# A change to a kernel

A Trainium2 kernel in Tile for eight cores. Each change is traced through the code before it is run; then its result is given, and at the end why.

## The inputs

From the reference program:

~~~python
D_MODEL = 1024
BATCH = 1
SEQ = 1024
DEPTH = 1
HEAD_DIM = 64
SWA_HEADS = 8
SWA_KV_HEADS = 2
SWA_WINDOW = 128
DSA_HEADS = 8
DSA_KV_RANK = 128
IDX_HEADS = 8
IDX_DIM = 64
IDX_TOPK_MAX = 256
DSA_QBLOCK = 128
REL_BUCKETS = 32
REL_MAX_DIST = 128
N_SELF_HEADS = SWA_HEADS + DSA_HEADS
MEM_LEN = 256
MEM_HEADS = 4
MEM_HEAD_DIM = D_MODEL // MEM_HEADS
D_FF = 4 * D_MODEL
DN_ALPHA = (2.0 * DEPTH) ** 0.25
DN_BETA = (8.0 * DEPTH) ** -0.25
LN_EPS = 1e-5
NEG_INF = -1e30
IN_SPLITS = (SWA_HEADS * HEAD_DIM,
             SWA_KV_HEADS * HEAD_DIM,
             SWA_KV_HEADS * HEAD_DIM,
             DSA_HEADS * HEAD_DIM,
             DSA_KV_RANK,
             IDX_HEADS * IDX_DIM,
             IDX_DIM,
             IDX_HEADS)
D_IN = sum(IN_SPLITS)
MIX_WIDTH = (SWA_HEADS + DSA_HEADS) * HEAD_DIM
kernel_name = "hybrid_swa_sink_dsa_deepnorm_block"
~~~

The reference program's inputs, by name, type and shape, before any split over the cores:

~~~text
x: bfloat16 [1, 1024, 1024]
mem: bfloat16 [1, 256, 1024]
ln_emb_g: bfloat16 [1024]
ln_emb_b: bfloat16 [1024]
w_in: bfloat16 [1, 1024, 1992]
b_in: bfloat16 [1, 1992]
swa_sinks: bfloat16 [1, 8]
dsa_kv_norm_g: bfloat16 [1, 128]
dsa_w_uk: bfloat16 [1, 8, 128, 64]
dsa_w_uv: bfloat16 [1, 8, 128, 64]
idx_k_ln_g: bfloat16 [1, 64]
idx_k_ln_b: bfloat16 [1, 64]
rel_bias: bfloat16 [32, 16]
w_o: bfloat16 [1, 1024, 1024]
b_o: bfloat16 [1, 1024]
ln1_g: bfloat16 [1, 1024]
ln1_b: bfloat16 [1, 1024]
xa_wq: bfloat16 [1, 1024, 1024]
xa_bq: bfloat16 [1, 1024]
xa_wkv: bfloat16 [1, 1024, 2048]
xa_bkv: bfloat16 [1, 2048]
xa_wo: bfloat16 [1, 1024, 1024]
xa_bo: bfloat16 [1, 1024]
ln2_g: bfloat16 [1, 1024]
ln2_b: bfloat16 [1, 1024]
w_up: bfloat16 [1, 1024, 4096]
b_up: bfloat16 [1, 4096]
w_down: bfloat16 [1, 4096, 1024]
b_down: bfloat16 [1, 1024]
ln3_g: bfloat16 [1, 1024]
ln3_b: bfloat16 [1, 1024]
~~~

## The kernel

This version passes the check below. Parts that the changes do not touch are left out, as marked.

~~~python
import math
import numpy as np
import ml_dtypes
import concourse.bass as bass
from concourse import mybir
BF = mybir.dt.bfloat16
F32 = mybir.dt.float32
AF = mybir.ActivationFunctionType
ALU = mybir.AluOpType
AX = mybir.AxisListType
NBF = ml_dtypes.bfloat16
T, D, W, DFF = 1024, 1024, 128, 4096
EPS = 1e-5
NEG = -1e30
ALPHA = 2.0 ** 0.25
RG = [list(range(8))]
TOPK = 256
WIN = 0.5 / 512
C_QA, C_KA, C_VA, C_QB, C_CB, C_IQ, C_IK = 0, 512, 640, 768, 1280, 1408, 1920
def input_shard_spec():
    four = ("core_a", "core_b")
    return {
        "mem": (None, "hbm", None),
        "xa_wq": (None, None, four),
        "xa_bq": (None, four),
        "xa_wo": (None, four, None),
    }
def _bucket(dist):
    n = np.maximum(dist, 0)
    nf = np.maximum(n, 1).astype(np.float32)
    large = 16 + (np.log(nf / np.float32(16)) / np.float32(math.log(8.0)) * np.float32(16)).astype(np.int32)
    return np.where(n < 16, n, np.minimum(large, 31))
def _tables():
    eye = np.eye(128, dtype=np.float32)
# ... lines 35 to 37 left out
    E = np.zeros((128, 8, 8, 16), np.float32)
    for i in range(8):
        for j in range(16):
            E[16 * i + j, i, :, j] = 1
    J16 = (q[:, None] % 16 == np.arange(16)[None]).astype(np.float32)
    G = (q[:, None] // 16 == np.arange(8)[None]).astype(np.float32)
    ident = eye.astype(NBF)
    stat = np.concatenate([a_hi * eye, a_lo * eye, E.reshape(128, 1024), J16, G], axis=1).astype(NBF)
    per = np.zeros((8, 128, 1024 + 256 + 1024), np.float32)
    key = (128 * np.arange(8)[:, None, None] + np.arange(8)[None, :, None] + 8 * np.arange(16)[None, None, :]).reshape(-1)
    s = key[:256]
    for r in range(8):
        OH = np.zeros((4, 32, 4, 256), np.float32)
# ... lines 51 to 54 left out
        per[r, :, 0:1024] = OH.reshape(128, 1024)
        rel = (r + 8 * (q % 16))[:, None] + 128 - s[None]
        per[r, :, 1024:1280] = np.where((rel >= 0) & (rel < W), 0, NEG)
        t = 8 * q + r
        per[r, :, 1280:2304] = np.where(key[None] <= t[:, None], 0, NEG)
    bis = np.zeros((128, 18, 2), np.float32)
    for m, N in enumerate((8, 9)):
        for n in range(N):
            h = 0.25 * 0.5 ** n
            bis[:, 9 * m + n] = (-h / 2, h / 2) if n < N - 1 else (-h - WIN * (m == 0), -WIN * (m == 0))
    return ident, stat, per.astype(NBF).reshape(8 * 128, 2304), bis.reshape(128, 36)
def kernel(tc, ins, outs):
    nc = tc.nc
# ... lines 68 to 72 left out
    d_bis = nc.inline_tensor(t_bis, name="c_bis")
    mm = nc.tensor.matmul
    dma = nc.sync.dma_start
    def gate(after, inst):
        tc.add_manual_dep(inst.ins, after.ins.name, mybir.DependencyInfo(mybir.DependencyClass.Sync, mybir.DependencyReason.DATA), reason="gate")
    def after(anchor, inst):
        tc.add_manual_dep(inst.ins, anchor.ins.name, mybir.DependencyInfo(mybir.DependencyClass.NoSync, mybir.DependencyReason.DATA), reason="order")
    import contextlib
    with contextlib.ExitStack() as es:
        per_ = es.enter_context(tc.sbuf_pool(name="persist", bufs=1))
        sm = es.enter_context(tc.sbuf_pool(name="small", bufs=2))
        ps = es.enter_context(tc.psum_pool(name="ps", bufs=1))
        def bank(name, dt=F32):
            return ps.tile([128, 512 if dt == F32 else 1024], dt, name=name, tag="b", bufs=4)
        def wide(name):
            return ps.tile([128, 1024], F32, name=name, tag="w", bufs=2)
        ident = per_.tile([128, 128], BF, name="ident")
        stat = per_.tile([128, 1304], BF, name="stat")
        aI = [stat[:, 0:128], stat[:, 128:256]]
        E = stat[:, 256:1280]
        J16 = stat[:, 1280:1296]
        G8 = stat[:, 1296:1304]
        ones = per_.tile([128, 128], BF, name="ones")
        neghalf = per_.tile([128, 1], F32, name="neghalf")
        pcol = per_.tile([128, 96], F32, name="pcol")
        nc.vector.memset(ones[:], 1.0)
        nc.vector.memset(neghalf[:], -0.5)
        AB = per_.tile([128, 8, 2176], BF, name="AB")
        xT0 = per_.tile([128, 8, 128], BF, name="xT0", tag="xT", bufs=2)
        mixT = per_.tile([128, 8, 128], BF, name="mixT")
        big = es.enter_context(tc.sbuf_pool(name="big", bufs=1))
        place = {}
        class Zone:
            def __init__(self, start, size):
                self.at, self.end = start, start + size
            def tile(self, shape, dt, name, over=None):
                if over is not None:
                    place[name] = place[over[0]] + over[1]
                    return big.tile(shape, dt, name=name, offset=place[name])
                n = int(np.prod(shape[1:])) * (4 if dt == F32 else 2)
                n = (n + 31) // 32 * 32
                t = big.tile(shape, dt, name=name, offset=self.at)
                place[name] = self.at
                self.at += n
                assert self.at <= self.end, (name, self.at, self.end)
                return t
        ZA, ZB = 66048, 64 * 1024
        za, zb = Zone(0, ZA), Zone(ZA, ZB)
        zc_ = Zone(ZA + ZB, 16384)
        brow = zb.tile([1, 1992], BF, name="brow")
        wo_sb = zc_.tile([128, 8, 1024], BF, name="wo_sb")
        x_sb = za.tile([128, 1024], BF, name="x_sb")
        wi = za.tile([128, 8, 1992], BF, name="wi")
        wA = zb.tile([128, 8, 200], BF, name="wA")
        brA = zb.tile([1, 200], BF, name="brA")
        percore = zb.tile([128, 2304], BF, name="percore")
        OH, BM, CM = percore[:, 0:1024], percore[:, 1024:1280], percore[:, 1280:2304]
        bis = zb.tile([128, 36], F32, name="bis")
        prow = za.tile([96, 128], BF, name="prow")
        prow0 = za.tile([32, 128], BF, name="prow0")
        igb = za.tile([128, 2, 64], BF, name="igb")
        b3row = per_.tile([128, 1024], BF, name="b3row")
        qa_ = nc.scalar.dma_start
        qp = nc.gpsimd.dma_start
        def rows(q, tile, dst, src):
            n = src.shape[0] // 128
            q(out=tile[dst:dst + n, :], in_=src.rearrange("(k p) -> k p", p=128))
        dma(out=x_sb[:], in_=ins["x"][0].rearrange("(p r) d -> p r d", r=8)[:, bass.ds(pid, 1), :].rearrange("p o d -> p (o d)"))
        wv = ins["w_in"][0].rearrange("(k p) n -> p k n", p=128)
        def load_wi(c0, c1):
            dma(out=wi[:, :, c0:c1], in_=wv[:, :, c0:c1])
        IQ = zb.tile([128, 8, 128], BF, name="IQ")
        QA = zb.tile([128, 8, 128], BF, name="QA")
        Sel = zb.tile([128, 8 * 144], BF, name="Sel")
        relL = zb.tile([128, 2, 528], BF, name="relL")
        negt = zb.tile([128, 128], BF, name="negt")
        ABm = zb.tile([128, 2176], BF, name="ABm")
        wuv = zb.tile([128, 8, 128], BF, name="wuv")
# ... lines 151 to 157 left out
        qp(out=brA[:, 128:200], in_=ins["b_in"][:, C_IK:1992])
        qp(out=igb[:, 0, :], in_=ins["idx_k_ln_g"][:, :].to_broadcast([128, 64]))
        qp(out=igb[:, 1, :], in_=ins["idx_k_ln_b"][:, :].to_broadcast([128, 64]))
        qp(out=brow[:], in_=ins["b_in"][:, :])
        dma(out=wA[:, :, 0:128], in_=wv[:, :, C_CB:C_CB + 128])
        dma(out=wA[:, :, 128:200], in_=wv[:, :, C_IK:1992])
        load_wi(C_KA, C_KA + 256)
        load_wi(C_IQ, C_IQ + 512)
        dma(out=stat[:], in_=d_stat[:])
        dma(out=percore[:], in_=d_per[:, :].rearrange("(r p) n -> r p n", p=128)[bass.ds(pid, 1)].rearrange("o p n -> (o p) n"))
        qp(out=bis[:], in_=d_bis[:])
        load_wi(C_QB, C_QB + 512)
        wukin = za.tile([128, 8, 64], BF, name="wukin")
        rel4 = za.tile([128, 16], BF, name="rel4")
        sink_b = za.tile([128, 2], BF, name="sink_b")
        hd = nc.sync.snap(pid // 2)
        wkv = za.tile([128, 8, 2, 256], BF, name="wkv")
        wkvv = ins["xa_wkv"][0].rearrange("(k p) (t h d) -> t p k h d", p=128, t=2, h=4)
        bkv = za.tile([1, 2, 256], BF, name="bkv")
        mem_sb = za.tile([128, 1024], BF, name="mem_sb")
        wq_sb = za.tile([128, 8, 256], BF, name="wq_sb")
        xwo = za.tile([128, 2, 1024], BF, name="xwo")
        def mem_loads(after):
            first = []
            for t in range(2):
                first.append(dma(out=wkv[:, :, t, :], in_=wkvv[t][:, :, bass.ds(hd, 1), :].rearrange("p k o d -> p k (o d)")))
                dma(out=bkv[:, t, :], in_=ins["xa_bkv"][0].rearrange("(t h d) -> t h d", t=2, h=4)[t, bass.ds(hd, 1), :])
            gate(after, first[0])
            dma(out=mem_sb[:], in_=ins["mem"][0])
            dma(out=wq_sb[:], in_=ins["xa_wq"][0].rearrange("(k p) n -> p k n", p=128))
            dma(out=xwo[:], in_=ins["xa_wo"][0].rearrange("(k p) n -> p k n", p=128))
        def late_loads(after):
            gate(after, dma(out=wukin[:], in_=ins["dsa_w_uk"][0].rearrange("a c d -> c a d")))
            load_wi(C_QA, C_QA + 512)
            for jl in range(4):
                dma(out=rel4[32 * jl:32 * jl + 32, :], in_=ins["rel_bias"][:, :])
            dma(out=sink_b[:, 0:1], in_=ins["swa_sinks"][0].unsqueeze(1).unsqueeze(1).to_broadcast([8, 16, 1]))
            dma(out=sink_b[:, 1:2], in_=ins["rel_bias"][31, 8:16].unsqueeze(1).unsqueeze(1).to_broadcast([8, 16, 1]))
            rows(dma, prow, 64, ins["xa_bq"][0])
            for g in range(2):
                for t in range(2):
                    dma(out=wo_sb[64 * g:64 * g + 64, 4 * t:4 * t + 4, :],
                        in_=ins["w_o"][0, 512 * t + 256 * g:512 * t + 256 * g + 256, :].rearrange("(a d) n -> d a n", d=64))
            for g in range(2):
                dma(out=wuv[:, 4 * g:4 * g + 4, 64 * g:64 * g + 64], in_=ins["dsa_w_uv"][0, 4 * g:4 * g + 4].rearrange("a c d -> c a d"))
            rows(dma, prow, 0, ins["ln1_g"][0])
            rows(dma, prow, 8, ins["ln1_b"][0])
            rows(dma, prow, 16, ins["ln2_g"][0])
            rows(dma, prow, 24, ins["ln2_b"][0])
            rows(dma, prow, 32, ins["b_up"][0])
            for n, k in enumerate(("b_o", "xa_bo", "b_down")):
                dma(out=b3row[32 * n:32 * n + 1, :], in_=ins[k][:, :])
        def warm(n, anchor, src):
            wb = bank("wb")
            for _ in range(n):
                i_ = mm(wb[:], lhsT=ident[:], rhs=src, start=True, stop=True)
                if anchor is not None:
                    after(anchor, i_)
            return i_
        def stats_of(srcs, eps=EPS):
            st = sm.tile([128, len(srcs), 6], F32, name="st")
            for n, s_ in enumerate(srcs):
                nc.vector.bn_stats(st[:, n, :], s_)
            mv = sm.tile([128, 2], F32, name="mv")
            nc.vector.bn_aggr(mv[:], st[:])
            ve = sm.tile([128, 1], F32, name="ve")
            nc.vector.tensor_scalar(ve[:], mv[:, 1:2], eps, None, ALU.add)
            rs = sm.tile([128, 1], F32, name="rs")
            nc.gpsimd.tensor_tensor(rs[:], ve[:], neghalf[:], ALU.pow)
            return mv, rs
        def normalize_T(src, gcol, bcol, xT):
            mv, rs = stats_of([src[:, 0:512], src[:, 512:1024]])
            nm = sm.tile([128, 1], F32, name="nm")
            nc.vector.tensor_scalar(nm[:], mv[:, 0:1], rs[:], -1.0, ALU.mult, ALU.mult)
            z = sm.tile([128, 1024], BF, name="z", tag="pp", bufs=3)
            nc.vector.tensor_scalar(z[:, 0:512], src[:, 0:512], mv[:, 0:1], rs[:], ALU.subtract, ALU.mult)
            nc.scalar.activation(z[:, 512:1024], src[:, 512:1024], AF.Identity, bias=nm[:], scale=rs[:])
            pts = [bank("ptz", BF), bank("ptz", BF)]
            for k in range(8):
                lt = nc.tensor.transpose(pts[k // 4][:, (k % 4) * 128:(k % 4 + 1) * 128], z[:, k * 128:(k + 1) * 128], ident[:])
            for kk in range(4):
                for h in range(2):
# ... lines 240 to 245 left out
            return lt
        def residual_bias(y, xT, bias):
            for c in range(2):
                mm(y[:, c * 512:(c + 1) * 512], lhsT=ones[32 * bias:32 * bias + 1, :], rhs=b3row[32 * bias:32 * bias + 1, c * 512:(c + 1) * 512], start=True, stop=False)
            for k in range(8):
                for a in aI:
                    mm(y[:, k * 128:(k + 1) * 128], lhsT=xT[:, k, :], rhs=a, start=False, stop=False)
        identf = zb.tile([128, 128], F32, name="identf")
        nc.vector.tensor_copy(identf[:], ident[:])
        pc0 = zb.tile([128, 32], F32, name="pc0")
# ... lines 256 to 258 left out
        xL0 = zb.tile([128, 8, 128], BF, name="xL0")
        t32 = zb.tile([128, 8, 128], F32, name="t32")
        z32 = zb.tile([128, 1024], F32, name="z32")
        w0 = warm(8, None, x_sb[:, 0:512])
        mv, rs = stats_of([x_sb[:, 0:512], x_sb[:, 512:1024]])
        nm = sm.tile([128, 1], F32, name="nm")
# ... lines 265 to 289 left out
        mm(pa[:, 0:200], lhsT=ones[0:1, 0:128], rhs=brA[0:1, :], start=True, stop=False)
        for n, xx in enumerate(xs):
            for k in range(8):
                mm(pa[:, 0:200], lhsT=xx[:, k, :], rhs=wA[:, k, :], start=False, stop=(n == 1 and k == 7))
        zc = za.tile([128, 512], BF, name="zc")
        ik32 = za.tile([128, 2, 64], F32, name="ik32")
        mv, rs = stats_of([pa[:, 128:192]])
        nc.vector.scalar_tensor_tensor(ik32[:, 0, :], pa[:, 128:192], mv[:, 0:1], igb[:, 0, :], ALU.subtract, ALU.mult)
        nc.vector.scalar_tensor_tensor(ik32[:, 1, :], ik32[:, 0, :], rs[:], igb[:, 1, :], ALU.mult, ALU.add)
        ikv = ik32[:, 1, :].unsqueeze(1).to_broadcast([128, 2, 64])
        zk = zc[:, 0:256].rearrange("p (l t d) -> p l t d", l=2, t=2)
        nc.vector.tensor_copy(zk[:, 0], ikv)
        nc.vector.tensor_tensor(zk[:, 1], ikv, zk[:, 0], ALU.subtract)
        pz = bank("pz", BF)
        mine1 = za.tile([128, 256], BF, name="mine1")
        mine2 = za.tile([128, 3, 128], BF, name="mine2")
        nc.tensor.transpose(pz[:, 0:128], zc[:, 0:128], ident[:])
        nc.tensor.transpose(pz[:, 128:256], zc[:, 128:256], ident[:])
        m1 = nc.vector.tensor_copy(mine1[:], pz[:, 0:256])
        ev1 = zb.tile([128, 8, 256], BF, name="ev1")
        ev2 = zb.tile([128, 8, 384], BF, name="ev2")
        def allgather(dst, src):
            with tc.collective(replica_groups=RG, shared_outs=[dst], sems=1) as cc:
                (recv,) = cc.sems
                cc.remote_dma_broadcast_einops(dst, src, remote_sem=recv, repeat="R p f -> S p R f")
                cc.wait_inc(recv, 16, acquire=[dst])
        allgather(ev1[:], mine1[:])
        mem_loads(m1)
        sq = sm.tile([128, 128], F32, name="sq")
        ss = sm.tile([128, 1], F32, name="ss")
        nc.scalar.activation(sq[:], pa[:, 0:128], AF.Square, accum_out=ss[:])
        ve2 = sm.tile([128, 1], F32, name="ve2")
        nc.vector.tensor_scalar(ve2[:], ss[:], 1.0 / 128, EPS, ALU.mult, ALU.add)
        rs2 = sm.tile([128, 1], F32, name="rs2")
        nc.gpsimd.tensor_tensor(rs2[:], ve2[:], neghalf[:], ALU.pow)
        nc.scalar.activation(zc[:, 256:384], pa[:, 0:128], AF.Identity, scale=rs2[:])
        nc.tensor.transpose(pz[:, 256:384], zc[:, 256:384], ident[:])
        nc.scalar.mul(mine2[:, 0, :], pz[:, 256:384], pc0[:, 16:17])
        sgn = za.tile([128, 8], F32, name="sgn")
        aiw = za.tile([128, 8], F32, name="aiw")
        nc.vector.tensor_scalar(sgn[:], pa[:, 192:200], 0.0, 2.0, ALU.is_ge, ALU.mult)
        nc.vector.tensor_scalar(sgn[:], sgn[:], -1.0, None, ALU.add)
        nc.vector.tensor_tensor(aiw[:], pa[:, 192:200], sgn[:], ALU.mult)
        def proj_T(out, col):
            mm(out, lhsT=brow[0:1, col:col + 128], rhs=ones[0:1, 0:128], start=True, stop=False)
            for k in range(8):
                mm(out, lhsT=wi[:, k, col:col + 128], rhs=xT0[:, k, :], start=False, stop=k == 7)
        pk = bank("pk")
        proj_T(pk[:, 0:128], C_KA)
        proj_T(pk[:, 128:256], C_VA)
        m2 = nc.scalar.copy(mine2[:, 1:3, :], pk[:, 0:256].rearrange("p (t n) -> p t n", t=2))
        allgather(ev2[:], mine2[:].rearrange("p t n -> p (t n)"))
        late_loads(m2)
        def proj_heads(col):
            out = bank("pq")
            for a in range(4):
                o = out[:, a * 128:(a + 1) * 128]
                mm(o, lhsT=brow[0:1, col + a * 128:col + a * 128 + 128], rhs=ones[0:1, 0:128], start=True, stop=False)
                for k in range(8):
                    mm(o, lhsT=wi[:, k, col + a * 128:col + a * 128 + 128], rhs=xT0[:, k, :], start=False, stop=k == 7)
            return out
        def by_head(t):
            return t[:].rearrange("p i (h j) -> p h i j", j=16)
        pi = bank("pi")
        mm(pi[:], lhsT=ones[0:1, 0:128], rhs=brow[0:1, C_IQ:C_IQ + 512], start=True, stop=False)
        for n, xx in enumerate(xs):
            for k in range(8):
                mm(pi[:], lhsT=xx[:, k, :], rhs=wi[:, k, C_IQ:C_IQ + 512], start=False, stop=(n == 1 and k == 7))
        q32 = zb.tile([128, 8, 64], F32, name="q32")
        qhl = zb.tile([128, 8, 2, 64], BF, name="qhl")
        for hh in range(2):
            hs = slice(4 * hh, 4 * hh + 4)
            nc.vector.tensor_tensor(q32[:, hs], pi[:, 256 * hh:256 * hh + 256].rearrange("p (h d) -> p h d", d=64), aiw[:, hs].unsqueeze(2).to_broadcast([128, 4, 64]), ALU.mult)
            nc.vector.tensor_copy(qhl[:, hs, 0, :], q32[:, hs])
            nc.vector.tensor_tensor(qhl[:, hs, 1, :], q32[:, hs], qhl[:, hs, 0, :], ALU.subtract)
            pqt = bank("pqt", BF)
            for h in range(4):
                last_t = nc.tensor.transpose(pqt[:, h * 128:(h + 1) * 128], qhl[:, 4 * hh + h].rearrange("p l d -> p (l d)"), ident[:])
            nc.scalar.copy(by_head(IQ)[:, 4 * hh:4 * hh + 4], pqt[:, 0:512].rearrange("p (a i j) -> p a i j", a=4, j=16))
        Wq = za.tile([128, 8, 16], BF, name="Wq")
        nc.vector.tensor_tensor(Wq[:], sgn[:].unsqueeze(2).to_broadcast([128, 8, 16]), J16.unsqueeze(1).to_broadcast([128, 8, 16]), ALU.mult)
        pw = bank("pw")
        mm(pw[:, 0:8], lhsT=Wq[:].rearrange("p h j -> p (h j)"), rhs=G8, start=True, stop=True)
        iwT = za.tile([128, 8], F32, name="iwT")
        nc.vector.tensor_copy(iwT[:], pw[:, 0:8])
        nc.vector.tensor_tensor(Sel[:].rearrange("p (i x) -> p i x", x=144)[:, :, 0:16],
                                J16.unsqueeze(1).to_broadcast([128, 8, 16]), iwT[:].unsqueeze(2).to_broadcast([128, 8, 16]), ALU.mult)
        def keys(ev, off, k0, nk):
            v = ev.rearrange("p R f -> p R f")[:, :, off:off + 128].rearrange("p R (i j) -> p i R j", j=16)
            return v[:, k0:k0 + nk]
        sc_ps = wide("sc_ps")
        for c in range(2):
            after(last_t, mm(sc_ps[:, c * 512:(c + 1) * 512], lhsT=ident[:], rhs=CM[:, c * 512:(c + 1) * 512], start=True, stop=False))
        lo = sm.tile([128, 1], F32, name="lo")
        hi2 = sm.tile([128, 2], F32, name="hi2")
        for c in range(2):
            for i in range(4 * c, 8):
                nk = min(4, i + 1 - 4 * c)
                pd = bank("pd")
                m = nk * 128
                for l in range(2):
                    mm(pd[:, 0:m], lhsT=IQ[:, i, :], rhs=keys(ev1[:], 128 * l, 4 * c, nk), start=l == 0, stop=l == 1)
                R = sm.tile([128, 2, 512], BF, name="R", tag="pp", bufs=3)
                nc.scalar.activation(R[:, 0, 0:m], pd[:, 0:m], AF.Relu)
                nc.vector.scalar_tensor_tensor(R[:, 1, 0:m], pd[:, 0:m], 0.0, R[:, 0, 0:m], ALU.max, ALU.subtract)
                for l in range(2):
                    last_sc = mm(sc_ps[:, c * 512:c * 512 + m], lhsT=Sel[:, 128 * i:128 * i + 128], rhs=R[:, l, 0:m],
                       start=False, stop=(i == 7 and l == 1))
            if c == 0:
                nc.vector.tensor_reduce(lo[:], sc_ps[:, 0:256], AX.X, ALU.min)
                nc.vector.tensor_scalar(lo[:], lo[:], -1e29, None, ALU.max)
            nc.vector.tensor_reduce(hi2[:, c:c + 1], sc_ps[:, 512 * c:512 * c + 512], AX.X, ALU.max)
        rng = sm.tile([128, 1], F32, name="rng")
        nc.vector.tensor_scalar(rng[:], hi2[:, 0:1], hi2[:, 1:2], lo[:], ALU.max, ALU.subtract)
        inv = sm.tile([128, 1], F32, name="inv")
        nc.vector.tensor_scalar(rng[:], rng[:], 2.0, 1e-30, ALU.mult, ALU.max)
        nc.vector.reciprocal(inv[:], rng[:])
        nlo = sm.tile([128, 1], F32, name="nlo")
        nc.vector.tensor_scalar(nlo[:], lo[:], inv[:], -1.0, ALU.mult, ALU.mult)
        y1s = zb.tile([128, 1024], BF, name="y1s", over=("xL0", 0))
        nc.vector.tensor_scalar(y1s[:, 0:512], sc_ps[:, 0:512], inv[:], nlo[:], ALU.mult, ALU.add)
        nc.scalar.activation(y1s[:, 512:1024], sc_ps[:, 512:1024], AF.Identity, bias=nlo[:], scale=inv[:])
        sc = zb.tile([128, 1024], F32, name="sc", over=("z32", 0))
        nc.scalar.activation(sc[:], sc_ps[:], AF.Identity, bias=nlo[:], scale=inv[:])
        junk = zb.tile([128, 1024], BF, name="junk", over=("q32", 0))
        def bisect(y, m, n_iter):
            cand = 0.25
            for n in range(n_iter):
                cnt = sm.tile([128, 1], F32, name="cnt")
                nc.vector.tensor_scalar(junk[:], y[:], cand if n == 0 else cand[:], 0.5 - TOPK, ALU.is_ge, ALU.add, accum_out=cnt[:])
                pr = sm.tile([128, 2], F32, name="pr")
                tb = bis[:, 18 * m + 2 * n:18 * m + 2 * n + 2]
                nc.vector.tensor_scalar(pr[:], tb, cand if n == 0 else cand[:], None, ALU.add)
                cand = sm.tile([128, 1], F32, name="cand")
                nc.vector.tensor_scalar(cand[:], cnt[:], pr[:, 0:1], pr[:, 1:2], ALU.max, ALU.min)
            return cand
        base = bisect(y1s, 0, 8)
        y2s = zb.tile([128, 1024], BF, name="y2s", over=("qhl", 0))
        nc.vector.tensor_scalar(y2s[:], sc[:], base[:], 128.0, ALU.subtract, ALU.mult)
        thr = bisect(y2s, 1, 9)
        Mk = zb.tile([128, 1024], BF, name="Mk", over=("xL0", 0))
        nc.vector.tensor_scalar(Mk[:], y2s[:], thr[:], NEG, ALU.is_lt, ALU.mult)
        ppb = bank("ppb", BF)
        nc.tensor.transpose(ppb[:, 0:96], prow[:], ident[0:96, 0:96])
        nc.scalar.copy(pcol[:], ppb[:, 0:96])
        memT = za.tile([128, 8, 128], BF, name="memT", over=("x_sb", 0))
        pt = bank("ptm", BF)
        for k in range(8):
            nc.tensor.transpose(pt[:, k * 128:(k + 1) * 128], mem_sb[:, k * 128:(k + 1) * 128], ident[:])
        nc.scalar.copy(memT[:].rearrange("p k n -> p (k n)"), pt[:])
        pkv = bank("pkv")
        for t in range(2):
            for db in range(2):
# ... lines 443 to 446 left out
        kvT = za.tile([128, 4, 128], BF, name="kvT")
        nc.scalar.copy(kvT[:].rearrange("p t n -> p (t n)"), pkv[:])
        wqT = za.tile([128, 2, 1024], BF, name="wqT")
        for db in range(2):
            pt = bank("ptw", BF)
            for k in range(8):
                nc.tensor.transpose(pt[:, k * 128:(k + 1) * 128], wq_sb[:, k, db * 128:db * 128 + 128], ident[:])
            nc.scalar.copy(wqT[:, db, :], pt[:])
        for c in range(2):
            pA = bank("pA")
            for kk in range(4):
                for db in range(2):
# ... lines 459 to 464 left out
        bqc = za.tile([128, 2], BF, name="bqc")
# ... lines 466 to 474 left out
        wukT = za.tile([128, 4, 128], BF, name="wukT")
        nc.scalar.copy(wukT[:], puk[:, 0:512].rearrange("p (a n) -> p a n", a=4))
        pqb = proj_heads(C_QB)
        qbT = za.tile([128, 4, 128], BF, name="qbT")
        nc.scalar.mul(qbT[:], pqb[:].rearrange("p (a n) -> p a n", a=4), 0.125)
        QL = zb.tile([128, 8, 128], BF, name="QL")
# ... lines 481 to 490 left out
        for tb in range(2):
# ... lines 492 to 495 left out
        sink = zb.tile([128, 2], F32, name="sink")
        nc.gpsimd.tensor_copy(sink[:], sink_b[:])
        nrel = zb.tile([128, 1], F32, name="nrel")
        nc.gpsimd.tensor_scalar(nrel[:], sink[:, 1:2], -1.0, None, ALU.mult)
        Bs = zb.tile([128, 256], BF, name="Bs")
        Bd = zb.tile([128, 256], BF, name="Bd")
        pb = bank("pb")
        for tb in range(2):
            for g in range(4):
                mm(pb[:, 256 * tb:256 * tb + 256], lhsT=relL[:, tb, 128 * g:128 * g + 128], rhs=OH[:, 256 * g:256 * g + 256], start=g == 0, stop=g == 3 and tb == 1)
            if tb == 0:
                mm(pb[:, 0:256], lhsT=ident[:], rhs=BM, start=False, stop=True)
        nc.scalar.copy(Bs[:], pb[:, 0:256])
        nc.scalar.activation(Bd[:], pb[:, 256:512], AF.Identity, bias=nrel[:])
        ctok = zb.tile([128, 8, 128], BF, name="ctok")
        vtok = zb.tile([128, 8, 128], BF, name="vtok")
        cT = zb.tile([128, 8, 128], BF, name="cT", over=("t32", 0))
        vT = zb.tile([128, 8, 128], BF, name="vT", over=("t32", 2048))
        for dst, off in ((cT, 0), (vT, 256)):
            nc.scalar.copy(dst[:].rearrange("p i (R j) -> p i R j", j=16), keys(ev2[:], off, 0, 8))
        for dst, src in ((ctok, cT), (vtok, vT)):
            pt = bank("ptk", BF)
            for kb in range(8):
                nc.tensor.transpose(pt[:, kb * 128:(kb + 1) * 128], src[:, kb, :], ident[:])
            nc.scalar.copy(dst[:].rearrange("p k n -> p (k n)"), pt[:])
        for hf in range(2):
            pls = wide("pls")
            plv = pls[:].rearrange("p (i n) -> p i n", n=256)
            for ii in range(4):
                i = 4 * hf + ii
                lq = QA[:, i, :]
                if i == 0:
                    after(last_sc, mm(plv[:, 0, 0:128], lhsT=ident[:], rhs=negt[:], start=True, stop=True))
                    mm(plv[:, 0, 128:256], lhsT=lq, rhs=keys(ev2[:], 128, 0, 1), start=True, stop=False)
                    mm(plv[:, 0, 128:256], lhsT=ident[:], rhs=Bs[:, 128:256], start=False, stop=True)
                else:
                    mm(plv[:, ii], lhsT=lq, rhs=keys(ev2[:], 128, i - 1, 2), start=True, stop=False)
                    mm(plv[:, ii], lhsT=ident[:], rhs=Bs[:], start=False, stop=True)
            nm4 = sm.tile([128, 4], F32, name="nm4")
            nc.vector.tensor_reduce(nm4[:], plv, AX.X, ALU.max)
            nc.vector.tensor_scalar(nm4[:], nm4[:], sink[:, 0:1], -1.0, ALU.max, ALU.mult)
            den = sm.tile([128, 4], F32, name="den4")
            pS = sm.tile([128, 4, 256], BF, name="pS", tag="pp", bufs=3)
            for ii in range(4):
                nc.scalar.activation(pS[:, ii, :], plv[:, ii], AF.Exp, bias=nm4[:, ii:ii + 1], accum_out=den[:, ii:ii + 1])
            es4 = sm.tile([128, 4], F32, name="es4")
            nc.scalar.activation(es4[:], nm4[:], AF.Exp, bias=sink[:, 0:1])
            nc.vector.tensor_tensor(den[:], den[:], es4[:], ALU.add)
            rc = sm.tile([128, 4], F32, name="rc4")
            nc.vector.reciprocal(rc[:], den[:])
            nc.gpsimd.tensor_tensor(pS[:], pS[:], rc[:].unsqueeze(2).to_broadcast([128, 4, 256]), ALU.mult)
            pt = bank("pts", BF)
            for n in range(8):
                nc.tensor.transpose(pt[:, n * 128:(n + 1) * 128], pS[:, n // 2, 128 * (n % 2):128 * (n % 2) + 128], ident[:])
            pST = sm.tile([128, 1024], BF, name="pST", tag="ppT")
            nc.scalar.copy(pST[:], pt[:])
            po = bank("po")
            for ii in range(4):
                i = 4 * hf + ii
                kbs = (i - 1, i) if i else (0,)
                for n, kb in enumerate(kbs):
                    c = 2 * ii + (kb - i + 1)
                    mm(po[:, ii * 128:(ii + 1) * 128], lhsT=vtok[:, kb, :], rhs=pST[:, c * 128:(c + 1) * 128], start=n == 0, stop=n == len(kbs) - 1)
            pov = po[:].rearrange("p (i h j) -> p h i j", i=4, h=8)
            for g in range(2):
                nc.scalar.copy(mixT[64 * g:64 * g + 64, 0:4, 64 * hf:64 * hf + 64].rearrange("p a (i j) -> p a i j", j=16),
                               pov[64 * g:64 * g + 64, 4 * g:4 * g + 4])
        olat = zb.tile([128, 8, 128], BF, name="olat")
        po = None
        for i in reversed(range(8)):
            n = (i + 1) * 128
# ... lines 567 to 576 left out
            nm = sm.tile([128, 1], F32, name="nmd")
            nc.vector.tensor_reduce(nm[:], pl[:, 0:n], AX.X, ALU.max, negate=True)
            den = sm.tile([128, 1], F32, name="dend")
            pD = sm.tile([128, 1024], BF, name="pD", tag="pp", bufs=3)
            nc.scalar.activation(pD[:, 0:n], pl[:, 0:n], AF.Exp, bias=nm[:], accum_out=den[:])
            rc = sm.tile([128, 1], F32, name="rcd")
            nc.vector.reciprocal(rc[:], den[:])
            nc.gpsimd.tensor_scalar(pD[:, 0:n], pD[:, 0:n], rc[:], None, ALU.mult)
            pt = bank("ptd", BF)
            for kb in range(i + 1):
                nc.tensor.transpose(pt[:, kb * 128:(kb + 1) * 128], pD[:, kb * 128:(kb + 1) * 128], ident[:])
            pDT = sm.tile([128, 1024], BF, name="pDT", tag="ppT")
            if i % 2 == 0:
                nc.scalar.copy(pDT[:, 0:n], pt[:, 0:n])
            else:
                nc.vector.tensor_copy(pDT[:, 0:n], pt[:, 0:n])
            if i % 4 == 3:
                po = bank("pod")
            for kb in range(i + 1):
                mm(po[:, (i % 4) * 128:(i % 4 + 1) * 128], lhsT=ctok[:, kb, :], rhs=pDT[:, kb * 128:(kb + 1) * 128], start=kb == 0, stop=kb == i)
            if i % 4 == 0:
                hf = i // 4
                nc.vector.tensor_copy(olat[:, :, 64 * hf:64 * hf + 64].rearrange("p h (i j) -> p h i j", j=16),
                                      po[:].rearrange("p (i h j) -> p h i j", i=4, h=8))
        pu = bank("pu")
        for a in range(4):
            for g in range(2):
                mm(pu[:, a * 128:(a + 1) * 128], lhsT=wuv[:, 4 * g + a, :], rhs=olat[:, 4 * g + a, :], start=g == 0, stop=g == 1)
        nc.vector.tensor_copy(mixT[:, 4:8, :], pu[:].rearrange("p (a n) -> p a n", a=4))
        up = per_
        print("zones", za.at, zb.at - ZA)
        za2, zb2 = Zone(0, ZA), Zone(ZA, ZB)
        wup = [za2.tile([128, 8, 512], BF, name=f"wup{c}") for c in range(8)]
        uv_ = ins["w_up"][0].rearrange("(k p) n -> p k n", p=128)
        for c in range(8):
            dma(out=wup[c][:], in_=uv_[:, :, c * 512:(c + 1) * 512])
        up = za2
        wdn = [zb2.tile([128, 4, 1024], BF, name=f"wdn{c}") for c in range(8)]
        dv_ = ins["w_down"][0].rearrange("(k p) n -> p k n", p=128)
        for c in range(8):
            dma(out=wdn[c][:], in_=dv_[:, 4 * c:4 * c + 4, :])
        y = wide("y1")
        residual_bias(y, xT0, 0)
# ... lines 620 to 623 left out
        xT1 = per_.tile([128, 8, 128], BF, name="xT1", tag="xT", bufs=2)
# ... lines 625 to 632 left out
        nm4 = sm.tile([128, 4], F32, name="nm4")
        den = sm.tile([128, 4], F32, name="den4")
        rc = sm.tile([128, 4], F32, name="rc4")
        pX = per2.tile([128, 1024], BF, name="pX")
        pXT = per2.tile([128, 1024], BF, name="pXT")
# ... lines 638 to 654 left out
        xT2 = per_.tile([128, 8, 128], BF, name="xT2", tag="xT", bufs=2)
# ... lines 656 to 658 left out
        g3b = zc2.tile([128, 2, 1024], BF, name="g3b")
        dma(out=g3b[:, 0, :], in_=ins["ln3_g"][:, :].to_broadcast([128, 1024]))
        dma(out=g3b[:, 1, :], in_=ins["ln3_b"][:, :].to_broadcast([128, 1024]))
        hT = zc2.tile([128, 32, 128], BF, name="hT")
        for c in range(8):
            pu = bank("pup")
            rl = sm.tile([128, 512], BF, name="rl", bufs=2)
# ... lines 666 to 677 left out
        t3 = big.tile([128, 1024], F32, name="t3", offset=16384)
        fin = big.tile([128, 1024], BF, name="fin", offset=20480)
        nc.vector.scalar_tensor_tensor(t3[:], y[:], mv[:, 0:1], g3b[:, 0, :], ALU.subtract, ALU.mult)
        nc.vector.scalar_tensor_tensor(fin[:], t3[:], rs[:], g3b[:, 1, :], ALU.mult, ALU.add)
        allf = big.tile([128, 8, 1024], BF, name="allf", offset=0)
# ... lines 683 to 687 left out
~~~

## The check

Each version is built for the chip and then run in the instruction-level simulator with its race detector on. The run must end, and the outputs must be finite and agree with the reference within bounds. A version can fail by a data race, a semaphore race, a deadlock, NaN or inf, wrong values, a read of memory that it has not written, or a refusal by the build. The simulator fills memory that was never written with NaN and refuses most reads of bytes that still belong to an earlier tile. Tile gives a tile its slot at its first write; tiles of one tag take their slots in the order in which the code first writes them, while other ready work may be reordered; a deadlock over slots is found when the kernel is built.

## Change 1, to the kernel above

~~~diff
--- before.py
+++ after.py
@@ -5,6 +5,7 @@
 from concourse import mybir
 BF = mybir.dt.bfloat16
 F32 = mybir.dt.float32
+F16 = mybir.dt.float16
 AF = mybir.ActivationFunctionType
 ALU = mybir.AluOpType
 AX = mybir.AxisListType
@@ -15,7 +16,7 @@
 ALPHA = 2.0 ** 0.25
 RG = [list(range(8))]
 TOPK = 256
-WIN = 0.5 / 512
+WIN = 2.0 ** -13
 C_QA, C_KA, C_VA, C_QB, C_CB, C_IQ, C_IK = 0, 512, 640, 768, 1280, 1408, 1920
 def input_shard_spec():
     four = ("core_a", "core_b")
@@ -58,10 +59,10 @@
         t = 8 * q + r
         per[r, :, 1280:2304] = np.where(key[None] <= t[:, None], 0, NEG)
     bis = np.zeros((128, 18, 2), np.float32)
-    for m, N in enumerate((8, 9)):
+    for m, N in enumerate((11, 7)):
         for n in range(N):
             h = 0.25 * 0.5 ** n
-            bis[:, 9 * m + n] = (-h / 2, h / 2) if n < N - 1 else (-h - WIN * (m == 0), -WIN * (m == 0))
+            bis[:, 11 * m + n] = (-h / 2, h / 2) if n < N - 1 else (-h - WIN * (m == 0), -WIN * (m == 0))
     return ident, stat, per.astype(NBF).reshape(8 * 128, 2304), bis.reshape(128, 36)
 def kernel(tc, ins, outs):
     nc = tc.nc
@@ -140,7 +141,7 @@
         dma(out=x_sb[:], in_=ins["x"][0].rearrange("(p r) d -> p r d", r=8)[:, bass.ds(pid, 1), :].rearrange("p o d -> p (o d)"))
         wv = ins["w_in"][0].rearrange("(k p) n -> p k n", p=128)
         def load_wi(c0, c1):
-            dma(out=wi[:, :, c0:c1], in_=wv[:, :, c0:c1])
+            return dma(out=wi[:, :, c0:c1], in_=wv[:, :, c0:c1])
         IQ = zb.tile([128, 8, 128], BF, name="IQ")
         QA = zb.tile([128, 8, 128], BF, name="QA")
         Sel = zb.tile([128, 8 * 144], BF, name="Sel")
@@ -166,7 +167,6 @@
         dma(out=stat[:], in_=d_stat[:])
         dma(out=percore[:], in_=d_per[:, :].rearrange("(r p) n -> r p n", p=128)[bass.ds(pid, 1)].rearrange("o p n -> (o p) n"))
         qp(out=bis[:], in_=d_bis[:])
-        load_wi(C_QB, C_QB + 512)
         wukin = za.tile([128, 8, 64], BF, name="wukin")
         rel4 = za.tile([128, 16], BF, name="rel4")
         sink_b = za.tile([128, 2], BF, name="sink_b")
@@ -177,17 +177,17 @@
         mem_sb = za.tile([128, 1024], BF, name="mem_sb")
         wq_sb = za.tile([128, 8, 256], BF, name="wq_sb")
         xwo = za.tile([128, 2, 1024], BF, name="xwo")
-        def mem_loads(after):
+        def mem_loads():
             first = []
             for t in range(2):
                 first.append(dma(out=wkv[:, :, t, :], in_=wkvv[t][:, :, bass.ds(hd, 1), :].rearrange("p k o d -> p k (o d)")))
                 dma(out=bkv[:, t, :], in_=ins["xa_bkv"][0].rearrange("(t h d) -> t h d", t=2, h=4)[t, bass.ds(hd, 1), :])
-            gate(after, first[0])
             dma(out=mem_sb[:], in_=ins["mem"][0])
             dma(out=wq_sb[:], in_=ins["xa_wq"][0].rearrange("(k p) n -> p k n", p=128))
             dma(out=xwo[:], in_=ins["xa_wo"][0].rearrange("(k p) n -> p k n", p=128))
-        def late_loads(after):
-            gate(after, dma(out=wukin[:], in_=ins["dsa_w_uk"][0].rearrange("a c d -> c a d")))
+        def late_loads(anchor):
+            gate(anchor, load_wi(C_QB, C_QB + 512))
+            dma(out=wukin[:], in_=ins["dsa_w_uk"][0].rearrange("a c d -> c a d"))
             load_wi(C_QA, C_QA + 512)
             for jl in range(4):
                 dma(out=rel4[32 * jl:32 * jl + 32, :], in_=ins["rel_bias"][:, :])
@@ -207,6 +207,7 @@
             rows(dma, prow, 32, ins["b_up"][0])
             for n, k in enumerate(("b_o", "xa_bo", "b_down")):
                 dma(out=b3row[32 * n:32 * n + 1, :], in_=ins[k][:, :])
+        mem_loads()
         def warm(n, anchor, src):
             wb = bank("wb")
             for _ in range(n):
@@ -314,7 +315,7 @@
                 cc.remote_dma_broadcast_einops(dst, src, remote_sem=recv, repeat="R p f -> S p R f")
                 cc.wait_inc(recv, 16, acquire=[dst])
         allgather(ev1[:], mine1[:])
-        mem_loads(m1)
+        late_loads(m1)
         sq = sm.tile([128, 128], F32, name="sq")
         ss = sm.tile([128, 1], F32, name="ss")
         nc.scalar.activation(sq[:], pa[:, 0:128], AF.Square, accum_out=ss[:])
@@ -334,12 +335,6 @@
             mm(out, lhsT=brow[0:1, col:col + 128], rhs=ones[0:1, 0:128], start=True, stop=False)
             for k in range(8):
                 mm(out, lhsT=wi[:, k, col:col + 128], rhs=xT0[:, k, :], start=False, stop=k == 7)
-        pk = bank("pk")
-        proj_T(pk[:, 0:128], C_KA)
-        proj_T(pk[:, 128:256], C_VA)
-        m2 = nc.scalar.copy(mine2[:, 1:3, :], pk[:, 0:256].rearrange("p (t n) -> p t n", t=2))
-        allgather(ev2[:], mine2[:].rearrange("p t n -> p (t n)"))
-        late_loads(m2)
         def proj_heads(col):
             out = bank("pq")
             for a in range(4):
@@ -366,6 +361,11 @@
             for h in range(4):
                 last_t = nc.tensor.transpose(pqt[:, h * 128:(h + 1) * 128], qhl[:, 4 * hh + h].rearrange("p l d -> p (l d)"), ident[:])
             nc.scalar.copy(by_head(IQ)[:, 4 * hh:4 * hh + 4], pqt[:, 0:512].rearrange("p (a i j) -> p a i j", a=4, j=16))
+        pk = bank("pk")
+        proj_T(pk[:, 0:128], C_KA)
+        proj_T(pk[:, 128:256], C_VA)
+        m2 = nc.scalar.copy(mine2[:, 1:3, :], pk[:, 0:256].rearrange("p (t n) -> p t n", t=2))
+        allgather(ev2[:], mine2[:].rearrange("p t n -> p (t n)"))
         Wq = za.tile([128, 8, 16], BF, name="Wq")
         nc.vector.tensor_tensor(Wq[:], sgn[:].unsqueeze(2).to_broadcast([128, 8, 16]), J16.unsqueeze(1).to_broadcast([128, 8, 16]), ALU.mult)
         pw = bank("pw")
@@ -406,27 +406,29 @@
         nc.vector.reciprocal(inv[:], rng[:])
         nlo = sm.tile([128, 1], F32, name="nlo")
         nc.vector.tensor_scalar(nlo[:], lo[:], inv[:], -1.0, ALU.mult, ALU.mult)
-        y1s = zb.tile([128, 1024], BF, name="y1s", over=("xL0", 0))
-        nc.vector.tensor_scalar(y1s[:, 0:512], sc_ps[:, 0:512], inv[:], nlo[:], ALU.mult, ALU.add)
-        nc.scalar.activation(y1s[:, 512:1024], sc_ps[:, 512:1024], AF.Identity, bias=nlo[:], scale=inv[:])
+        y1s = zb.tile([128, 1024], F16, name="y1s", over=("xL0", 0))
         sc = zb.tile([128, 1024], F32, name="sc", over=("z32", 0))
-        nc.scalar.activation(sc[:], sc_ps[:], AF.Identity, bias=nlo[:], scale=inv[:])
-        junk = zb.tile([128, 1024], BF, name="junk", over=("q32", 0))
+        for c in range(2):
+            cs = slice(512 * c, 512 * c + 512)
+            nc.scalar.activation(sc[:, cs], sc_ps[:, cs], AF.Identity, bias=nlo[:], scale=inv[:])
+            nc.vector.tensor_scalar(y1s[:, cs], sc[:, cs], -1.0, None, ALU.max)
+        nc.gpsimd.tensor_scalar(sc[:], sc[:], -1.0, None, ALU.max)
+        junk = zb.tile([128, 1024], F16, name="junk", over=("q32", 0))
         def bisect(y, m, n_iter):
             cand = 0.25
             for n in range(n_iter):
                 cnt = sm.tile([128, 1], F32, name="cnt")
-                nc.vector.tensor_scalar(junk[:], y[:], cand if n == 0 else cand[:], 0.5 - TOPK, ALU.is_ge, ALU.add, accum_out=cnt[:])
+                ci = nc.vector.tensor_scalar(junk[:], y[:], cand if n == 0 else cand[:], 0.5 - TOPK, ALU.is_ge, ALU.add, accum_out=cnt[:])
                 pr = sm.tile([128, 2], F32, name="pr")
-                tb = bis[:, 18 * m + 2 * n:18 * m + 2 * n + 2]
-                nc.vector.tensor_scalar(pr[:], tb, cand if n == 0 else cand[:], None, ALU.add)
+                tb = bis[:, 22 * m + 2 * n:22 * m + 2 * n + 2]
+                after(ci, nc.vector.tensor_scalar(pr[:], tb, cand if n == 0 else cand[:], None, ALU.add))
                 cand = sm.tile([128, 1], F32, name="cand")
                 nc.vector.tensor_scalar(cand[:], cnt[:], pr[:, 0:1], pr[:, 1:2], ALU.max, ALU.min)
             return cand
-        base = bisect(y1s, 0, 8)
-        y2s = zb.tile([128, 1024], BF, name="y2s", over=("qhl", 0))
-        nc.vector.tensor_scalar(y2s[:], sc[:], base[:], 128.0, ALU.subtract, ALU.mult)
-        thr = bisect(y2s, 1, 9)
+        base = bisect(y1s, 0, 11)
+        y2s = zb.tile([128, 1024], F16, name="y2s", over=("qhl", 0))
+        nc.vector.tensor_scalar(y2s[:], sc[:], base[:], 1024.0, ALU.subtract, ALU.mult)
+        thr = bisect(y2s, 1, 7)
         Mk = zb.tile([128, 1024], BF, name="Mk", over=("xL0", 0))
         nc.vector.tensor_scalar(Mk[:], y2s[:], thr[:], NEG, ALU.is_lt, ALU.mult)
         ppb = bank("ppb", BF)
@@ -532,17 +534,19 @@
                     mm(plv[:, ii], lhsT=lq, rhs=keys(ev2[:], 128, i - 1, 2), start=True, stop=False)
                     mm(plv[:, ii], lhsT=ident[:], rhs=Bs[:], start=False, stop=True)
             nm4 = sm.tile([128, 4], F32, name="nm4")
-            nc.vector.tensor_reduce(nm4[:], plv, AX.X, ALU.max)
-            nc.vector.tensor_scalar(nm4[:], nm4[:], sink[:, 0:1], -1.0, ALU.max, ALU.mult)
+            with tc.high_priority():
+                nc.vector.tensor_reduce(nm4[:], plv, AX.X, ALU.max)
+                nc.vector.tensor_scalar(nm4[:], nm4[:], sink[:, 0:1], -1.0, ALU.max, ALU.mult)
             den = sm.tile([128, 4], F32, name="den4")
             pS = sm.tile([128, 4, 256], BF, name="pS", tag="pp", bufs=3)
             for ii in range(4):
                 nc.scalar.activation(pS[:, ii, :], plv[:, ii], AF.Exp, bias=nm4[:, ii:ii + 1], accum_out=den[:, ii:ii + 1])
             es4 = sm.tile([128, 4], F32, name="es4")
             nc.scalar.activation(es4[:], nm4[:], AF.Exp, bias=sink[:, 0:1])
-            nc.vector.tensor_tensor(den[:], den[:], es4[:], ALU.add)
             rc = sm.tile([128, 4], F32, name="rc4")
-            nc.vector.reciprocal(rc[:], den[:])
+            nc.gpsimd.tensor_tensor(den[:], den[:], es4[:], ALU.add)
+            with tc.high_priority():
+                nc.vector.reciprocal(rc[:], den[:])
             nc.gpsimd.tensor_tensor(pS[:], pS[:], rc[:].unsqueeze(2).to_broadcast([128, 4, 256]), ALU.mult)
             pt = bank("pts", BF)
             for n in range(8):
@@ -581,23 +585,28 @@
             nc.scalar.activation(pD[:, 0:n], pl[:, 0:n], AF.Exp, bias=nm[:], accum_out=den[:])
             rc = sm.tile([128, 1], F32, name="rcd")
             nc.vector.reciprocal(rc[:], den[:])
-            nc.gpsimd.tensor_scalar(pD[:, 0:n], pD[:, 0:n], rc[:], None, ALU.mult)
+            rcB = sm.tile([128, 128], F32, name="rcB")
+            nc.gpsimd.tensor_copy(rcB[:], rc[:].to_broadcast([128, 128]))
             pt = bank("ptd", BF)
             for kb in range(i + 1):
                 nc.tensor.transpose(pt[:, kb * 128:(kb + 1) * 128], pD[:, kb * 128:(kb + 1) * 128], ident[:])
             pDT = sm.tile([128, 1024], BF, name="pDT", tag="ppT")
-            if i % 2 == 0:
+            if i not in (6, 3):
                 nc.scalar.copy(pDT[:, 0:n], pt[:, 0:n])
             else:
                 nc.vector.tensor_copy(pDT[:, 0:n], pt[:, 0:n])
             if i % 4 == 3:
                 po = bank("pod")
+                pr_ = bank("prc")
             for kb in range(i + 1):
                 mm(po[:, (i % 4) * 128:(i % 4 + 1) * 128], lhsT=ctok[:, kb, :], rhs=pDT[:, kb * 128:(kb + 1) * 128], start=kb == 0, stop=kb == i)
+            nc.tensor.transpose(pr_[:, (i % 4) * 128:(i % 4 + 1) * 128], rcB[:], identf[:])
             if i % 4 == 0:
                 hf = i // 4
-                nc.vector.tensor_copy(olat[:, :, 64 * hf:64 * hf + 64].rearrange("p h (i j) -> p h i j", j=16),
-                                      po[:].rearrange("p (i h j) -> p h i j", i=4, h=8))
+                rcT = sm.tile([128, 512], F32, name="rcT", bufs=1)
+                nc.scalar.copy(rcT[:], pr_[:])
+                nc.vector.tensor_tensor(olat[:, :, 64 * hf:64 * hf + 64].rearrange("p h (i j) -> p h i j", j=16),
+                                        po[:].rearrange("p (i h j) -> p h i j", i=4, h=8), rcT[:].rearrange("p (i h j) -> p h i j", i=4, h=8), ALU.mult)
         pu = bank("pu")
         for a in range(4):
             for g in range(2):
~~~

### Trace

1. The diff in order:
   - `F16` is added and `WIN` becomes 2^-13.
   - The `bis` table splits 11+7 instead of 8+9.
   - `load_wi` returns its DMA, and the `C_QB` load moves into `late_loads`.
   - `mem_loads()` loses its gate and runs before `warm`; `late_loads` is gated on `m1`.
   - `pk`, `m2` and the `ev2` gather move behind the IQ loop (tag "b").
   - `y1s`, `junk` and `y2s` become F16; `sc` is built in halves and clamped at -1; `bisect` gains an `after` edge.
   - The sliding-window softmax gains `tc.high_priority()`, and the `den` add moves to GpSimd.
   - The sparse-attention loop replaces the `pD` scaling with `rcB`, the bank `prc`, `rcT` and a multiply into `olat`.

2. Table. Rows are `11 * m + n`: m=0 gives 0..10, m=1 gives 11..17, which fills 18. The reader takes `22 * m + 2 * n`, and the last slice is 34:36 of 36. Both sides agree, and no row is left zero.

3. First bisection. `cand` starts at 0.25 with steps h/2: 2^-3 at n=0, 2^-8 at n=5, 2^-12 at n=9. After n=9 the lowest candidate is 0.25-(0.25-2^-12)=2^-12. At n=10 h=2^-12, so the pair is (-2^-12-2^-13, -2^-13), and the lowest base is -2^-13. The max/min clamp holds: `cnt` is at least 0.5 or at most -0.5, outside the candidate interval. Does the second window cover the F16 rounding? In [0.25, 0.5) half an ulp is 2^-13, so the true 256th score lies in [base, base+2^-11]; times 1024 that is 0 to 0.5. The second search spans exactly that, with final step 2^-8/1024=2^-18, finer than the old 2^-10/128=2^-17. Precision improves.

4. F16 range. Could -1e30 overflow? `nc.vector.tensor_scalar(y1s[:, cs], sc[:, cs], -1.0, None, ALU.max)` clamps before the cast, and GpSimd clamps `sc` before `y2s` reads it. The extremes of `y2s` are (-1-0.5)*1024=-1536 and about 512, inside F16. A row with t<255 has lo=-1e29, so valid entries become 0.5 and masked ones -4.5, clamped to -1. Its count stays below 256, base is -2^-13 and `thr` is 0. Valid entries at about 512 are kept and masked ones at about -1024 get NEG. For t=255 the first 256 columns are keys 0..255, all valid, so lo is finite.

5. Overlays. `y1s` is 2048 bytes on `xL0` (2048), `junk` 2048 on `q32` (8*64*4=2048), `y2s` 2048 on `qhl` (2048), `sc` 4096 on `z32` (4096). The GpSimd in-place clamp follows the two `y1s` reads; Tile tracks that write-after-read and the later read by `y2s`. Counts accumulate into F32 `cnt`.

6. The name `after`. Formerly the helpers' parameter hid the function; inside `bisect` it means the function, and `after(ci, ...)` gets two Vector instructions in program order. No cycle can form.

7. Loads. `hd`, `wkv` and `rows` are defined before the `mem_loads()` call. Its destinations have bytes in `za` that no earlier tile holds, so losing the gate removes only a delay. Is `C_QB` written before `proj_heads(C_QB)`? `late_loads(m1)` precedes it in the code, and Tile orders that read after the DMA. The removed `m2` gate protected no memory: the late destinations are separate tiles too. The zeroing of `wuv` is in unprinted lines, but those stand before either call site.

8. Moved `pk`. First writes under tag "b" run pa, pz, pi, pqt, pqt, pk, pw. pa, pz, pi and the first pqt fill four slots. The second pqt can take pa's, whose readers `st`, `ik32`, `sq`, `zc`, `sgn`, `aiw` need nothing later. pk can use pz's, freed by `mine1` and `mine2[:, 0]`. Neither waits on pk. `ev2` is still gathered after all three parts of `mine2` are written, and before `keys(ev2[:]...)`. Every core keeps the order ev1, ev2, with separate `cc.sems`.

9. Sliding window. The `den` add is SBUF only, legal for GpSimd, and sits between the `accum_out` writes and the reciprocal through tracked tiles. Priority on the reduce cannot outrun its `plv` matmuls.

10. Sparse-loop values. `rcB[p, m]` is rc[p]; the F32 transpose against `identf` gives `pr_[m, q]`=rc[q] in all partitions, matching the query columns of `po`. The output is F32 like the input, as a transpose requires. `identf` is written early and not overlaid until `wdn`, which Tile must hold behind this read. Trips i=7,6,5,4 fill columns 384, 256, 128, 0 before `rcT` is copied; i=3..0 repeat in a second bank. All 512 columns are written. The multiply has shapes [128,8,4,16] throughout, and only `po` is in PSUM; the Trainium skill's PSUM page allows a Vector instruction one PSUM tensor input. The three free dimensions fit the 3-D pattern, since the partition is not one of its step pairs. Unnormalised exponentials are at most 1, so BF16 holds them.

11. Slots of "b" in that loop. Is there a cycle? The order is ptd7, pod, prc, ptd6, ptd5, ptd4, then ptd3, pod', prc'. pod and prc stay held until i=4, leaving two slots for ptd. ptd5 takes ptd7's, and ptd4 takes ptd6's, each freed by its copy into `pDT`. Strict rotation would hand ptd4 the slot of pod and lock, but Tile allocates from a free pool. ptd3 takes a freed ptd slot; pod' and prc' follow later releases. `rcB` has two buffers freed by transposes; `rcT` has one, and its second write waits only for the i=4 multiply. No cycle.

12. Space. per_: 256+2624+256+32+384+34816+4096+2048+2048=46560. big: 66048+65536+16384=147968. The printed sm tiles: 6144 (pp)+4096 (ppT)+2048 (rl)+1024 (sq)+1536 of small columns=14848. The sum is 209376. New: rcB 2*512 and rcT 2048, 3072, giving 212448. The SBUF page gives roughly 208 KiB usable on trn2, leaving about 400 bytes. Unprinted lines may hold a few more small tiles; `per2` (4096) with `g3b` and `hT` would exactly fill a 16384 zone, so it likely adds none. What is printed fits, narrowly.

13. Weighing. No certain fault was found. The riskiest new access is the `prc` bank held across four trips beside `pod`; the `pDT` copies that free ptd slots, with free-pool allocation, close it. The remaining doubts are the margin of about 400 bytes, a build refusal, and slot order, a deadlock. The forecast is a pass.

Verdict before the run: it passes the check (chance of passing: 77 in 100).

### Result

The version passed the check.

## Why change 1 passed

A near version produced NaN or inf:

~~~text
concourse.bass_interp.WorkerFailure: Worker process crashed during simulation: 1 (exit code 1), 2 (exit code 1), 3 (exit code 1), 4 (exit code 1), 5 (exit code 1), 6 (exit code 1), 7 (exit code 1), 8 (exit code 1)
Worker 1 raised bass_rust.NonfiniteError: y1s_500 has 37152 nonfinite elements, 28.3447265625%
(The other workers' errors are in this exception's `raised`, and on stderr.)
~~~

From that version to this one:

~~~diff
--- before.py
+++ after.py
@@ -408,8 +408,10 @@
         nc.vector.tensor_scalar(nlo[:], lo[:], inv[:], -1.0, ALU.mult, ALU.mult)
         y1s = zb.tile([128, 1024], F16, name="y1s", over=("xL0", 0))
-        nc.vector.tensor_scalar(y1s[:, 0:512], sc_ps[:, 0:512], inv[:], nlo[:], ALU.mult, ALU.add)
-        nc.scalar.activation(y1s[:, 512:1024], sc_ps[:, 512:1024], AF.Identity, bias=nlo[:], scale=inv[:])
         sc = zb.tile([128, 1024], F32, name="sc", over=("z32", 0))
-        nc.scalar.activation(sc[:], sc_ps[:], AF.Identity, bias=nlo[:], scale=inv[:])
+        for c in range(2):
+            cs = slice(512 * c, 512 * c + 512)
+            nc.scalar.activation(sc[:, cs], sc_ps[:, cs], AF.Identity, bias=nlo[:], scale=inv[:])
+            nc.vector.tensor_scalar(y1s[:, cs], sc[:, cs], -1.0, None, ALU.max)
+        nc.gpsimd.tensor_scalar(sc[:], sc[:], -1.0, None, ALU.max)
         junk = zb.tile([128, 1024], F16, name="junk", over=("q32", 0))
         def bisect(y, m, n_iter):
~~~

Why it holds: the place where it could most easily have broken is the cast of scores to F16. `CM` puts `NEG` (-1e30) on every masked key, and after scaling by `inv[:]` such an entry lies far outside F16 in a row whose first 256 keys are all visible. `nc.vector.tensor_scalar(y1s[:, cs], sc[:, cs], -1.0, None, ALU.max)` clamps the F32 value before it is written as F16, and `nc.gpsimd.tensor_scalar(sc[:], sc[:], -1.0, None, ALU.max)` does so before `y2s` reads `sc`.

The near version wrote `y1s` as F16 directly from `sc_ps`. Its message counts 37152 nonfinite elements. For r = 0 the rows with t = 8q ≥ 255 are q = 32 to 127, and the sum of 1023 - 8q over them is 98208 - 61056 = 37152, which is 28.34 % of 131072. That is every masked key of those rows. Rows with t < 255 add none: there `lo` is -1e29, so masked keys become about -4.5.

The old kernel held the same values in BF, protected by that dtype's range. The deciding rule comes from the code and the message: clamp before the narrow write. Whether a chip gives infinity here is not run.

The trace in hindsight. The forecast was right. Step 4 decided it: it asks whether -1e30 overflows F16 and quotes the clamp; its figures -1536, about 512, 0.5 and -4.5 recount correctly. One false step: step 7, "the late destinations are separate tiles too". `load_wi(C_QB, C_QB + 512)` and `load_wi(C_QA, C_QA + 512)` write columns 768 to 1280 and 0 to 512 of the shared `wi`, apart from the `C_KA` and `C_IQ` columns in use.

Steps 7 (zeroing of `wuv`), 8 (where `pa` is made) and 12 (unprinted tiles) rested on left-out lines; the space sum of 212448 bytes recounts. The pass settles step 13's doubts in the build and simulator: space was found and the slots did not lock.

To carry over. When a score buffer that carries a -1e30 mask is narrowed from BF to F16, check that each such write clamps in F32 first, and test rows where the scaling does not shrink the mask.
